# A change to a kernel

A Trainium2 kernel in raw Bass. Each change is traced through the code before it is run; then its result is given, and at the end why.

## The inputs

From the reference program:

~~~python
D_MODEL = 1024
BATCH = 1
SEQ = 512
DEPTH = 1
HEAD_DIM = 64
NSA_HEADS = 6
NSA_KV_HEADS = 2
NSA_GROUP = NSA_HEADS // NSA_KV_HEADS
CMP_BLOCK = 32
CMP_STRIDE = 16
CMP_HIDDEN = 256
SLC_BLOCK = 64
SLC_TOPN = 8
WIN = 512
NSA_QB = 64
FORCE_SCORE = 1e9
DIL_PAIRS = ((128, 1), (512, 4), (2048, 16))
DIL_HPG = 2
DIL_HEADS = DIL_HPG * len(DIL_PAIRS)
DIL_QB = 128
HG_HEADS = 4
HG_DIM = 64
HG_CHUNK = 64
LB_TINY = 1e-30
D_FF = 4 * D_MODEL
PLE_DIM = 256
EPS = 1e-6
NEG = -1e30
NSA_Q_W = NSA_HEADS * HEAD_DIM
NSA_KV_W = NSA_KV_HEADS * HEAD_DIM
DIL_W = DIL_HEADS * HEAD_DIM
HG_W = HG_HEADS * HG_DIM
IN_WIDTHS = (NSA_Q_W,) + (NSA_KV_W,) * 6 + (3 * NSA_HEADS,) + (DIL_W,) * 3 + (HG_W,) * 4
IN_TOTAL = sum(IN_WIDTHS)
MIX_W = NSA_Q_W + DIL_W + HG_W
kernel_name = 'hybrid_nsa_dilated_hgrn2_parallel'
_drawn_inputs = setup_inputs
def setup_inputs(seed: int = 0) -> dict:
    key = jax.random.key(seed)
    ks = jax.random.split(key, 18)
    f32 = jnp.float32
    def nrm(k, shape, fan_in):
        return jax.random.normal(k, shape, f32) * (fan_in ** -0.5)
    def gain(k, shape):
        return 1.0 + 0.05 * jax.random.normal(k, shape, f32)
    return {
        'x': jax.random.normal(ks[0], (BATCH, SEQ, D_MODEL), f32),
        'p': jax.random.normal(ks[1], (DEPTH, BATCH, SEQ, PLE_DIM), f32),
        'w_in': nrm(ks[2], (DEPTH, D_MODEL, IN_TOTAL), D_MODEL),
        'w_out': nrm(ks[3], (DEPTH, MIX_W, D_MODEL), MIX_W),
        'cmp_pos': 0.02 * jax.random.normal(ks[4], (DEPTH, 2, CMP_BLOCK, HEAD_DIM), f32),
        'cmp_w1': nrm(ks[5], (DEPTH, 2, CMP_BLOCK * HEAD_DIM, CMP_HIDDEN), CMP_BLOCK * HEAD_DIM),
        'cmp_w2': nrm(ks[6], (DEPTH, 2, CMP_HIDDEN, HEAD_DIM), CMP_HIDDEN),
        'hg_lb': 0.1 * jax.random.normal(ks[7], (DEPTH, HG_W), f32),
        'g_pre_mix': gain(ks[8], (DEPTH, D_MODEL)),
        'g_post_mix': gain(ks[9], (DEPTH, D_MODEL)),
        'g_pre_mlp': gain(ks[10], (DEPTH, D_MODEL)),
        'g_post_mlp': gain(ks[11], (DEPTH, D_MODEL)),
        'w_up': nrm(ks[12], (DEPTH, D_MODEL, D_FF), D_MODEL),
        'w_down': nrm(ks[13], (DEPTH, D_FF, D_MODEL), D_FF),
        'g_ple': gain(ks[14], (DEPTH, D_MODEL)),
        'w_ple_gate': nrm(ks[15], (DEPTH, D_MODEL, D_MODEL), D_MODEL),
        'w_ple_proj': nrm(ks[16], (DEPTH, PLE_DIM, D_MODEL), PLE_DIM),
    }
def setup_inputs(seed=0):
    import zlib
    import numpy as np
    out = dict(_drawn_inputs(seed))
    spreads = {}
    factors = {'cmp_pos': 6.727, 'g_ple': 23.925}
    for name, (base, spread) in spreads.items():
        noise = np.random.default_rng([zlib.crc32(name.encode()), seed]).standard_normal(out[name].shape)
        drawn = base * np.exp(spread * noise) if base else spread * noise
        out[name] = jnp.asarray(drawn.astype(out[name].dtype))
    for name, factor in factors.items():
        out[name] = (out[name] * factor).astype(out[name].dtype)
    return out
~~~

## The kernel

This version passes the check below. Parts that the changes do not touch are left out, as marked.

~~~python
import concourse.bass as bass
from concourse import mybir
from contextlib import ExitStack
import numpy as np
P = 128
SEQ, DM, DFF, PLE = 512, 1024, 4096, 256
TT = SEQ // P
KT = DM // P
HD = 64
NH, NKV, NG = 6, 2, 3
CB, CS, NC, NCP = 32, 16, 31, 32
DIL = 4
HGH = 4
MIX_ORDER = (0, 1, 2, 6, 7, 3, 4, 5)
PAN = 2048
EPS = 1e-6
NEG = -1e30
X_SPLIT = -40.0
LOG_TINY = float(np.log(1e-30))
N_IN = 18
G_PT = N_IN
G_PLE = G_PT + 1
G_OUT = G_PLE + 1
G_MLP = G_OUT + 4
EIGHTHS = 8
G_GATE = G_MLP + 4 * EIGHTHS
N_PANELS = G_GATE + 4
C_NQ, C_KC, C_KS, C_VS, C_KW, C_VW, C_GT = 0, 384, 640, 768, 896, 1024, 1152
C_DQ, C_DK, C_DV, C_HQ, C_HF, C_HI, C_HG = 1170, 1554, 1938, 2322, 2578, 2834, 3090
# ... lines 30 to 32 left out
TB_NSA = TB_D12 + 2 * 256
TB_CMP = TB_NSA + NH * SEQ
TB_RST = TB_CMP + NKV * TT * NG * NCP
TB_W = TB_RST + SEQ
LEVELS = (2, 4, 8, 16, 32, 64, 128)
HGC = 64
def slopes():
    n = 12
    s = (2.0 ** (-8.0 * np.arange(1, n + 1) / n)).reshape(-1, 4)
    return s[:, 2:].reshape(-1).astype(np.float32), s[:, :2].reshape(-1).astype(np.float32)
# ... lines 43 to 68 left out
def level_masks():
    s, q = np.arange(P)[:, None], np.arange(P)[None, :]
    m = [(s // L == q // L) & (q // (L // 2) == s // (L // 2) + 1) for L in LEVELS]
    return np.stack(m, 1).astype(np.int32)
def build(nc, xn, wst, gpre, gvec, gpost, pos, w2, ctab, lmask, eye, out):
    fp32, f32r, i32 = mybir.dt.float32, mybir.dt.float32r, mybir.dt.int32
    ALU, ACT, AX = mybir.AluOpType, mybir.ActivationFunctionType, mybir.AxisListType
    ctx = ExitStack()
    with ctx:
        def sb(name, shape, dt):
            return ctx.enter_context(nc.sbuf_tensor(name, shape, dt))
        def sem(name):
            return ctx.enter_context(nc.semaphore(name))
        raw = sb("raw", [P, 2, PAN], fp32)
        Whi = sb("Whi", [P, 2, PAN], f32r)
        Wlo = sb("Wlo", [P, 2, PAN], f32r)
# ... lines 85 to 88 left out
        AW = 26500
        arena = sb("arena", [P, AW], fp32)
        PB = [ctx.enter_context(nc.psum_tensor(f"bank{i}", [P, 512], fp32)) for i in range(8)]
        at = [0]
        def take(n):
            a = at[0]
            at[0] += n
            assert at[0] <= AW, at[0]
            return a
        def view(a, n):
            return arena[:, a:a + n]
        tab = view(take(TB_W), TB_W)
        aT = take(11 * SEQ)
        T = view(aT, 11 * SEQ).rearrange("p (j t) -> p j t", t=SEQ)
        Q0, KS, KW, DQ0, DK0 = 0, 3, 4, 5, 8
        V = view(take(5 * SEQ), 5 * SEQ).rearrange("p (v j e) -> p v j e", v=5, e=P)
        VS, VW, DV0 = 0, 1, 2
        HG = view(take(1024), 1024).rearrange("p (i c) -> p i c", i=TT)
# ... lines 107 to 112 left out
        CHN = view(take(512), 512).rearrange("p (b j) -> p b j", b=2)
        HQ = view(aX, 1024).rearrange("p (j t) -> p j t", j=2)
        HF = view(aX + 1024, 1024).rearrange("p (j t) -> p j t", j=2)
        HI = view(aX + 2048, 1024).rearrange("p (i c) -> p i c", i=TT)
        tA, tB, tC, tD = (view(aX + 3072 + 1024 * n, 1024) for n in range(4))
        AD = view(aX + 7168, 2048).rearrange("p (h i t) -> p h i t", h=HGH, i=TT)
        AO = view(aT + DQ0 * SEQ, 3072).rearrange("p (h b t) -> p h b t", h=HGH, t=P)
        PT = view(aX, 8192).rearrange("p (a b j t) -> p a b j t", a=2, b=2, j=TT)
        SR = view(aX + 8192, 4 * SEQ).rearrange("p (a n) -> p a n", a=4)
        PC = view(aX, 768)
        PCT = HG.rearrange("p i c -> p (i c)").rearrange("p (k t) -> p k t", k=NKV)
        DPT = view(aX, 2 * 768).rearrange("p (a b t) -> p a b t", a=2, t=P)
        DSR = view(aX + 1536, 3 * 768).rearrange("p (a n) -> p a n", a=3)
        XN = view(aX, 4096).rearrange("p (i n) -> p i n", i=TT)
# ... lines 127 to 129 left out
        KCV = view(aC, 1024).rearrange("p (b t) -> p b t", b=2)
        KD = view(aC + 1024, 1024).rearrange("p (b a u) -> p b a u", b=2, a=2)
        CT = view(aC, 1984).rearrange("p (b m k n) -> p b m k n", b=2, m=16, k=NKV)
        CA = view(aC + 2048, 1024).rearrange("p (b k u) -> p b k u", b=2, k=NKV)
        GS = view(aC, 1024)
        CHS = view(aC + 1024, 512)
        CHa = take(2 * 2 * 62)
        CH = view(CHa, 248).rearrange("p (b j n) -> p b j n", b=2, j=2)
        PR = view(TB_NSA, 4096).rearrange("p (i n) -> p i n", i=TT)
        assert TB_NSA + 4096 <= TB_W
        at[0] = TB_W
        H = view(take(4096), 4096).rearrange("p (i n) -> p i n", i=TT)
        Y = view(take(4096), 4096).rearrange("p (i n) -> p i n", i=TT)
        GB = view(take(2048), 2048).rearrange("p (a n) -> p a n", a=2)
# ... lines 144 to 170 left out
        raw_in = [sem("raw_in0"), sem("raw_in1")]
# ... lines 172 to 180 left out
        hi_done = sem("hi_done")
        lo_done = sem("lo_done")
# ... lines 183 to 208 left out
        hg_ev = sem("hg_ev")
# ... lines 210 to 223 left out
        cs_ev = sem("cs_ev")
        cs_exp = sem("cs_exp")
        cs_p = sem("cs_p")
        ct_mm = sem("ct_mm")
        ct_ev = sem("ct_ev")
        s_mm = sem("s_mm")
        s_ev = sem("s_ev")
        p_exp = sem("p_exp")
        p_done = sem("p_done")
        t_mm = sem("t_mm")
        t_ev = sem("t_ev")
        pv_done = sem("pv_done")
        ds_mm = sem("ds_mm")
        ds_ev = sem("ds_ev")
        dp_exp = sem("dp_exp")
        dp_done = sem("dp_done")
        dt_mm = sem("dt_mm")
        dt_ev = sem("dt_ev")
        dpv_done = sem("dpv_done")
        y_mm = sem("y_mm")
        y_ev = sem("y_ev")
        eps_set = sem("eps_set")
        y_sq = sem("y_sq")
        y_first = sem("y_first")
        y_gain = sem("y_gain")
# ... lines 249 to 270 left out
        def t_job(g, c, dst, scale=1.0):
            jobs.append((g, "T", c, P, None, dst, scale))
        def b_job(g, w, t, parts):
            jobs.append((g, "B", 0, w, t, parts, 1.0))
# ... lines 275 to 292 left out
        t_job(13, P, dv[0])
        t_job(14, 0, dv[1])
        for g in range(2):
            jobs.append((15, "X", 0, P, g, V[:, DV0 + 1 + g], 1.0))
        for j in range(2):
            t_job(15, j * P, T[:, DQ0 + j, :], -HD ** -0.5)
        t_job(16, 0, T[:, DQ0 + 2, :], -HD ** -0.5)
        t_job(16, P, T[:, DK0, :])
        for j in range(2):
            t_job(17, j * P, T[:, DK0 + 1 + j, :])
        panel_jobs = {g: [n for n, j in enumerate(jobs) if j[0] == g] for g in range(N_IN)}
        jobs_by = [sum(1 for j in jobs if j[0] <= g) for g in range(N_IN)]
        LEVEL_AT = {0: 4, 1: 6, 2: 8, 3: 9, 4: 10, 5: 11, 6: 12, 7: 13, 8: 14, 9: 15}
        steps = [("norm0",), ("scale0",), ("split", 1)]
        for g in range(N_IN):
            steps.append(("gemm", g))
            here = [lev for lev in LEVEL_AT if LEVEL_AT[lev] == g]
            if here:
                steps.append(("level_mm", here[0]))
            if g == 10:
                steps.append(("gates",))
            if g == 11:
                steps.append(("cmp_mlp",))
            if g == 15:
                steps.append(("hg_values",))
            if g == 16:
                steps.append(("cmp_scores",))
            if g == 3:
                steps.append(("cmp_im2col",))
            if g + 2 < G_PLE:
                steps.append(("split", g + 2))
            if g == 1:
                steps.append(("decay",))
            if g == 2:
# ... lines 327 to 330 left out
        PAIRS = (3, 5, 7, 9)
        def last_use(g):
            if g in PAIRS:
                return half_done, PAIRS.index(g) + 1
            if g < N_IN:
                return job_done, jobs_by[g]
            if g < G_OUT:
                return y_mm, 8
            if g < G_MLP:
                c = g - G_OUT
                return (half_done, 5 + c // 2) if c % 2 == 0 else (y_mm, 8 + 2 * c + 2)
            if g < G_GATE:
                q = g - G_MLP
                e, c = q // 4, q % 4
                return (up_mm, 4 * e + 2 * c + 2) if c < 2 else (dn_mm, 8 * e + 4 * (c - 2) + 4)
            c = g - G_GATE
            return (half_done, 7 + c // 2) if c % 2 == 0 else (gt_mm, 2 * c + 2)
        NLEV = 10
        HGB = (4, 5, 6, 7)
        rows = [(h, b, i) for h in range(NH) for b in range(2) for i in range(TT)]
        ROWB, TRB, OB = (0, 1, 2), (3, 4, 5), (6, 7)
        drows = [(r, hh) for r in range(DIL) for hh in range(2)]
        block = ctx.enter_context(nc.Block())
        @block.sync
        def _(sp):
            def load_panel(g):
                if g >= 2:
                    sp.wait_ge(lo_done, g - 1)
                sp.dma_start(raw[:, g % 2, :], wst[g]).then_inc(raw_in[g % 2], 16)
            for t in range(TT):
                sp.dma_start(XN[:, t, :], xn[t * P:(t + 1) * P, :]).then_inc(x_in[t], 16)
# ... lines 362 to 366 left out
            for g in range(2, G_OUT + 2):
                load_panel(g)
                if g == 5:
                    sp.wait_ge(kd_done, 1)
                    for b in range(2):
                        for par in range(2):
                            for k in range(NKV):
                                sp.dma_start(CA[par * HD:(par + 1) * HD, b, k, :],
                                             KD[k * HD:(k + 1) * HD, b, par, :]).then_inc(cmp_in, 16)
            sp.wait_ge(dpv_done, len(drows))
            sp.wait_ge(mix_lo, KT)
            sp.dma_start(H, xn.rearrange("(i p) n -> p i n", p=P)).then_inc(res_in, 16)
# ... lines 379 to 382 left out
            with sp.Fori(0, EIGHTHS // 2) as i:
                for c in range(8):
                    sp.wait_ge(lo_done, G_MLP + 2 + c - 1 + i * 8)
                    sp.dma_start(raw[:, (G_MLP + c) % 2, :],
                                 wst[bass.ds(G_MLP + 2 + c + i * 8, 1), :, :].rearrange("o p n -> (o p) n")
                                 ).then_inc(raw_in[(G_MLP + c) % 2], 16)
            for g in range(G_GATE + 2, N_PANELS):
                load_panel(g)
# ... lines 391 to 397 left out
        def _(pool):
            nc.gpsimd.memset(eps, EPS).then_inc(eps_set, 1)
            pool.dma_start(gvec_s[:, :, :], gvec).then_inc(small_in, 16)
            pool.dma_start(pos_s[:, :, :], pos).then_inc(small_in, 16)
            pool.dma_start(w2s, w2).then_inc(small_in, 16)
            pool.wait_ge(raw_in[0], 16)
            pool.dma_start(tab, ctab).then_inc(tab_in, 16)
            for u in (Uhi, Ulo):
                nc.gpsimd.memset(u[:, 3, 448:512].bitcast(fp32), 0.0).then_inc(z_done, 1)
            nc.gpsimd.memset(kcT, 0.0).then_inc(z_done, 1)
            nc.gpsimd.memset(vcR, 0.0).then_inc(z_done, 1)
            pool.wait_ge(job_evac, jobs_by[2])
            nc.gpsimd.tensor_copy(KD, KCV.rearrange("p b (u a) -> p b a u", a=2)).then_inc(kd_done, 1)
            pool.wait_ge(hg_k, 1)
            nc.gpsimd.memset(boff, 0.0).then_inc(off_seq, 1)
            done = 1
            bl = blk.rearrange("p (j c) -> p j c", j=2)
            for m, half in enumerate((1, 2, 4)):
                bo = boff[:, m * 16:(m + 1) * 16].rearrange("p (j c) -> p j c", j=2)
                for c0 in range(0, 8, 2 * half):
                    todo = [(c, bl[:, :, c], None if c == c0 + half - 1 else bo[:, :, c + 1])
                            for c in range(c0 + half - 1, c0 - 1, -1)]
                    todo += [(c, bl[:, :, c - 1], bo[:, :, c - 1]) for c in range(c0 + half + 1, c0 + 2 * half)]
                    for c, own, before in todo:
                        pool.wait_ge(off_seq, done)
                        if before is None:
                            nc.gpsimd.tensor_copy(bo[:, :, c], own).then_inc(off_seq, 1)
                        else:
                            nc.gpsimd.tensor_tensor(bo[:, :, c], own, before, ALU.add).then_inc(off_seq, 1)
                        done += 1
            pool.wait_ge(off_seq, done)
            nc.gpsimd.memset(warm, 0.0).then_inc(off_done, 1)
            pool.wait_ge(h_done, TT)
            nc.gpsimd.memset(Y, 0.0).then_inc(dn_ev, 1)
            for t in range(TT):
                pool.wait_ge(y_sq, 12 + t + 1)
                yv = Y[:, t, 512:1024]
                nc.gpsimd.tensor_tensor(yv, yv, GB[:, 1, 512:1024], ALU.mult).then_inc(y_gain2, 1)
        @block.scalar
        def _(act):
            seq = [0]
            def link(ins):
                seq[0] += 1
                ins.then_inc(act_seq, 1)
                act.wait_ge(act_seq, seq[0])
            def hi(g, count=None):
                act.wait_ge(raw_in[g % 2], 16 * (g // 2 + 1) if count is None else count)
                if count is None and g >= 2:
                    act.wait_ge(*last_use(g - 2))
                nc.scalar.activation(Whi[:, g % 2, :], raw[:, g % 2, :], ACT.Copy).then_inc(hi_done, 1)
            for step in steps:
                if step[0] == "norm0":
# ... lines 450 to 461 left out
                elif step[0] == "scale0":
                    act.wait_ge(gain_in, 16)
                    act.wait_ge(raw_in[0], 16)
                    for m in range(2):
                        nc.scalar.activation(Whi[:, 0, m * 1024:(m + 1) * 1024], raw[:, 0, m * 1024:(m + 1) * 1024],
                                             ACT.Copy).then_inc((w_hi, hi_done)[m], 1)
                        for k in range(4 * m, 4 * m + 4):
                            act.wait_ge(x_turned, k + 1)
# ... lines 470 to 473 left out
                elif step[0] == "gemm":
                    for n in panel_jobs[step[1]]:
# ... lines 476 to 480 left out
                        if kind == "B":
                            for a, (c, cw, part) in enumerate(dst):
# ... lines 483 to 485 left out
                                ins = nc.scalar.activation(part, piece, ACT.Copy)
                            ins.then_inc(job_evac, 1)
                            continue
                        if kind == "H":
                            src = src[0:2 * NC, 0:256]
                        elif kind == "X":
                            src = src.rearrange("p (r e) -> p r e", e=P)
                        nc.scalar.activation(dst, src, ACT.Copy, scale=scale).then_inc(job_evac, 1)
                elif step[0] == "decay":
                    act.wait_ge(hx, 1)
# ... lines 496 to 504 left out
                elif step[0] == "level_start":
                    for lev in (1, 2):
                        act.wait_ge(arg_done, lev)
                        nc.scalar.activation(tA, tA, ACT.Exp).then_inc(dec_done, 1)
                elif step[0] == "level" and step[1] < 9:
                    act.wait_ge(arg_done, step[1] + 1)
                    nc.scalar.activation(tA, tA, ACT.Exp).then_inc(dec_done, 1)
                elif step[0] == "cmp_im2col":
                    act.wait_ge(ct_done, 1)
                    nc.scalar.activation(Uhi[:, :, :].rearrange("p a t -> p (a t)")[:, 0:1984],
                                         view(aC, 1984), ACT.Copy).then_inc(ct_hi, 1)
                elif step[0] == "gates":
                    act.wait_ge(job_evac, jobs_by[10])
# ... lines 518 to 521 left out
                elif step[0] == "cmp_mlp":
                    act.wait_ge(chT_mm, 1)
                    nc.scalar.activation(view(CHa, 248), PB[7][:, 0:248], ACT.Copy).then_inc(chT_ev, 1)
                elif step[0] == "hg_values":
                    for a in range(2):
                        act.wait_ge(hgo_mm, a + 1)
                        nc.scalar.activation(tA[:, a * 512:(a + 1) * 512], PB[HGB[a]][:, :], ACT.Copy).then_inc(hgo_ev, 1)
                    act.wait_ge(hx, 4)
                    nc.scalar.activation(hgs, hgs, ACT.Sqrt).then_inc(hy, 1)
                elif step[0] == "hg_mix":
                    for j in range(2):
                        act.wait_ge(mixT_mm, j + 1)
                        nc.scalar.activation(Xhi[:, 6 + j, :], PB[HGB[2 + j]][:, :], ACT.Copy).then_inc(mix_hi, 1)
                elif step[0] == "cmp_scores":
                    act.wait_ge(cs_ev, 1)
                    nc.scalar.activation(PC, PC, ACT.Exp, scale=-1.0).then_inc(cs_exp, 1)
                elif step[0] == "cmp_turn":
                    for k in range(NKV):
                        act.wait_ge(ct_mm, k + 1)
                        nc.scalar.activation(PCT[0:96, k, :], PB[4 + k][0:96, :], ACT.Copy).then_inc(ct_ev, 1)
                elif step[0] == "nsa":
                    def t_copy(n):
                        h, b, i = rows[n]
                        act.wait_ge(t_mm, n + 1)
                        if i == 0 and b == 0 and h >= 2:
                            act.wait_ge(pv_done, h - 1)
                        nc.scalar.activation(PT[:, h % 2, b, 0:i + 1, i * P:(i + 1) * P],
                                             PB[TRB[n % 3]][:, 0:(i + 1) * P].rearrange("p (j t) -> p j t", t=P),
                                             ACT.Copy).then_inc(t_ev, 1)
                    def mix_evac(j):
                        act.wait_ge(pv_done, 2 * j + 2)
                        nc.scalar.activation(Xhi[:, j, :], PB[OB[j % 2]][:, :], ACT.Copy).then_inc(mix_hi, 1)
                    for n in range(len(rows) + 3):
                        if n < len(rows):
                            w = (rows[n][2] + 1) * P
                            act.wait_ge(s_ev, n + 1)
                            nc.scalar.activation(SR[:, n % 4, 0:w], SR[:, n % 4, 0:w], ACT.Exp,
                                                 bias=mneg[:, n:n + 1], scale=-1.0,
                                                 accum_out=den[:, n:n + 1]).then_inc(p_exp, 1)
                        if 3 <= n < len(rows) + 3:
                            t_copy(n - 3)
                        if n == 24:
                            hi(G_PLE)
                        if n >= 27 and (n - 27) % 16 == 0:
                            mix_evac((n - 27) // 16)
                elif step[0] == "dil":
                    def dt_copy(n):
                        if n >= 2:
                            act.wait_ge(dpv_done, n - 1)
                        act.wait_ge(dt_mm, n + 1)
                        nc.scalar.activation(DPT[:, n % 2, 0:4, :], PB[3][:, :].rearrange("p (j t) -> p j t", t=P),
                                             ACT.Copy).then_inc(dt_ev, 1)
                        nc.scalar.activation(DPT[:, n % 2, 4:6, :], PB[4][:, 0:256].rearrange("p (j t) -> p j t", t=P),
                                             ACT.Copy).then_inc(dt_ev, 1)
                    for n in range(len(drows) + 2):
                        if n < len(drows):
# ... lines 578 to 585 left out
                        if n >= len(drows):
                            hi(G_OUT + n - len(drows))
                    act.wait_ge(dpv_done, len(drows))
                    for g in range(3):
                        nc.scalar.activation(Xhi[:, 3 + g, :].rearrange("p (i r) -> p i r", r=DIL),
                                             PB[5 + g][:, :].rearrange("p (r i) -> p i r", r=DIL),
                                             ACT.Copy).then_inc(mix_hi, 1)
            def y_half(a, nh, t):
                if a == 0:
                    act.wait_ge(y_mm, 8 + 4 * nh + t + 1)
                    return PB[4 * nh + t][:, :]
                act.wait_ge(dn_ev, 1 + 8 * (EIGHTHS - 1) + 4 * nh + t + 1)
                return Y[:, t, nh * 512:(nh + 1) * 512]
            def first_halves(a):
                for t in range(TT):
                    src = y_half(a, 0, t)
                    if a:
                        act.wait_ge(y_sq, 4 + t + 1)
                    nc.scalar.activation(squares[:, t % 2, :], src, ACT.Square,
                                         accum_out=ss_a[:, 4 * a + t:4 * a + t + 1]).then_inc(y_sq, 1)
                    act.wait_ge(y_sq, 8 * a + t + 1)
# ... lines 607 to 637 left out
            def mlp_turn(i, last):
                for e in range(2):
                    for c in range(4):
                        if c < 2:
                            for f in range(2 * c, 2 * c + 2):
# ... lines 643 to 646 left out
                                act.wait_ge(up_sq, i * 8 + u + 1)
                                nc.scalar.activation(Uhi[:, f, :], usq[:, f % 2, :], ACT.Copy).then_inc(up_hi, 1)
                        if last and e == 1 and c == 3:
                            continue
# ... lines 651 to 673 left out
        def _(dve):
            seq = [0]
            def link(ins):
                seq[0] += 1
                ins.then_inc(dve_seq, 1)
                dve.wait_ge(dve_seq, seq[0])
            def lo(g, count=None):
                dve.wait_ge(hi_done, g + 1 if count is None else count)
                nc.vector.tensor_tensor(Wlo[:, g % 2, :], raw[:, g % 2, :], Whi[:, g % 2, :].bitcast(fp32),
                                        ALU.subtract).then_inc(lo_done, 1)
            V2 = nc.vector
            def level_args(lev):
# ... lines 686 to 688 left out
                if lev <= 6:
                    L = LEVELS[lev - 1]
# ... lines 691 to 708 left out
            def level_products(lev):
                dve.wait_ge(dec_done, lev)
                if lev > 1:
                    dve.wait_ge(hg_mm, 4 * lev)
                link(V2.tensor_tensor(tC, HQ.rearrange("p j t -> p (j t)"), tA, ALU.mult))
                V2.tensor_tensor(tD, HF.rearrange("p j t -> p (j t)"), tA, ALU.mult).then_inc(qk_done, 1)
            for step in steps:
# ... lines 716 to 764 left out
                elif step[0] == "level_mm":
                    lev = step[1]
                    for h in range(HGH):
# ... lines 768 to 774 left out
                        elif lev <= 7:
                            dve.wait_ge(hg_ev, 4 * (lev - 1) + h + 1)
                            V2.copy_predicated(AD[:, h], masks[:, lev - 1, :].unsqueeze(1).broadcast_to([P, TT, P]),
                                               pb3).then_inc(hg_ev, 1)
                        elif lev == 8:
                            V2.tensor_copy(AO[:, h, 0:2, :], pb3[:, 0:2, :]).then_inc(hg_ev, 1)
                        else:
                            V2.tensor_copy(AO[:, h, 2:6, :], pb3).then_inc(hg_ev, 1)
                elif step[0] == "cmp_im2col":
                    dve.wait_ge(cmp_in, 8 * 16)
                    last = None
                    for b in range(2):
                        for k in range(NKV):
                            for mh in range(2):
# ... lines 789 to 791 left out
                                if b == 1 and k == 1 and mh == 1:
                                    ins.then_inc(ct_done, 1)
                    dve.wait_ge(ct_hi, 1)
                    dve.wait_ge(ct_done, 1)
                    V2.tensor_tensor(Ulo[:, :, :].rearrange("p a t -> p (a t)")[:, 0:1984], view(aC, 1984),
                                     Uhi[:, :, :].rearrange("p a t -> p (a t)")[:, 0:1984].bitcast(fp32),
                                     ALU.subtract).then_inc(ct_lo, 1)
                elif step[0] == "gates":
                    chn, hg = CHN[0:2 * NC, :, :].rearrange("p b j -> p (b j)"), HG.rearrange("p i c -> p (i c)")
# ... lines 801 to 822 left out
                elif step[0] == "hg_mix":
                    for j in range(2):
                        dve.wait_ge(mix_hi, j + 1)
                        V2.tensor_tensor(Xlo[:, 6 + j, :], PB[HGB[2 + j]][:, :], Xhi[:, 6 + j, :].bitcast(fp32),
                                         ALU.subtract).then_inc(mix_lo, 1)
                elif step[0] == "cmp_scores":
                    dve.wait_ge(gate_sig, 3)
# ... lines 830 to 834 left out
                    link(V2.tensor_scalar(cst, cst, 1e25, None, ALU.min))
                    V2.tensor_tensor(pc3, pc3, cst.unsqueeze(2).broadcast_to([P, 24, NCP]), ALU.subtract).then_inc(cs_ev, 1)
                    dve.wait_ge(cs_exp, 1)
                    link(V2.tensor_reduce(csum, pc3, AX.X, ALU.add))
# ... lines 839 to 845 left out
                elif step[0] == "nsa":
                    gv = gates.rearrange("p (i h b) -> p i h b", h=NH, b=3)
                    def normalise(n):
                        h, b, i = rows[n]
                        w = (i + 1) * P
                        dve.wait_ge(p_exp, n + 1)
                        link(V2.reciprocal(rden[:, n:n + 1], den[:, n:n + 1]))
                        V2.tensor_scalar(SR[:, n % 4, 0:w], SR[:, n % 4, 0:w], rden[:, n:n + 1],
                                         gv[:, i, h, 1 + b:2 + b], ALU.mult, ALU.mult).then_inc(p_done, 1)
                    def mix_lo_part(j):
                        dve.wait_ge(mix_hi, 2 + j + 1)
                        V2.tensor_tensor(Xlo[:, j, :], PB[OB[j % 2]][:, :], Xhi[:, j, :].bitcast(fp32),
                                         ALU.subtract).then_inc(mix_lo, 1)
                    for n in range(len(rows) + 3):
                        if n < len(rows):
                            h, b, i = rows[n]
                            w = (i + 1) * P
                            dve.wait_ge(s_mm, n + 1)
                            if n >= 4:
                                dve.wait_ge(t_mm, n - 3)
                            V2.tensor_tensor_reduce(out=SR[:, n % 4, 0:w], in0=ntab[:, h, SEQ - w:SEQ],
                                                    in1=PB[ROWB[n % 3]][:, 0:w], scale=1.0, scalar=3e38,
                                                    op0=ALU.add, op1=ALU.min,
                                                    accum_out=mneg[:, n:n + 1]).then_inc(s_ev, 1)
                        if 1 <= n < len(rows) + 1:
                            normalise(n - 1)
                        if n == 25:
                            lo(G_PLE)
                        if n >= 27 and (n - 27) % 16 == 0:
                            mix_lo_part((n - 27) // 16)
                elif step[0] == "dil":
                    def normalise(n):
                        dve.wait_ge(dp_exp, n + 1)
                        link(V2.reciprocal(rden[:, 48 + n:49 + n], den[:, 48 + n:49 + n]))
                        V2.tensor_scalar(DSR[:, n % 3, :], DSR[:, n % 3, :], rden[:, 48 + n:49 + n], None,
                                         ALU.mult).then_inc(dp_done, 1)
                    for n in range(len(drows) + 1):
                        if n < len(drows):
                            r, hh = drows[n]
                            dve.wait_ge(ds_mm, n + 1)
                            if n >= 3:
                                dve.wait_ge(dt_mm, n - 2)
                            link(V2.tensor_tensor_reduce(out=DSR[:, n % 3, 0:SEQ], in0=d0tab[:, hh, 3 - r:3 - r + SEQ],
                                                         in1=PB[0][:, :],
                                                         scale=1.0, scalar=3e38, op0=ALU.add, op1=ALU.min,
                                                         accum_out=st[:, 32 + n:33 + n]))
                            link(V2.tensor_tensor_reduce(out=DSR[:, n % 3, SEQ:768], in0=d12tab[:, hh, :],
                                                         in1=PB[1][:, 0:256],
                                                         scale=1.0, scalar=3e38, op0=ALU.add, op1=ALU.min,
                                                         accum_out=st[:, 40 + n:41 + n]))
                            V2.tensor_tensor(mneg[:, 48 + n:49 + n], st[:, 32 + n:33 + n], st[:, 40 + n:41 + n],
                                             ALU.min).then_inc(ds_ev, 1)
                        if n >= 1:
                            normalise(n - 1)
                        if n == 1:
                            mix_lo_part(2)
                        if n < len(drows):
                            dve.wait_ge(y_mm, n + 1)
                            V2.tensor_copy(PR[:, n % TT, (n // TT) * 512:(n // TT + 1) * 512], PB[2][:, :]).then_inc(y_ev, 1)
                    lo(G_OUT)
                    lo(G_OUT + 1)
                    for g in range(3):
                        dve.wait_ge(mix_hi, 5 + g + 1)
                        V2.tensor_tensor(Xlo[:, 3 + g, :].rearrange("p (i r) -> p i r", r=DIL),
                                         PB[5 + g][:, :].rearrange("p (r i) -> p i r", r=DIL),
                                         Xhi[:, 3 + g, :].bitcast(fp32).rearrange("p (i r) -> p i r", r=DIL),
                                         ALU.subtract).then_inc(mix_lo, 1)
            def first_halves(a):
                if a == 0:
                    dve.wait_ge(res_in, 48)
                for t in range(TT):
                    dve.wait_ge(y_sq, 8 * a + t + 1)
                    V2.tensor_tensor(Y[:, t, 0:512], PB[t][:, :] if a == 0 else Y[:, t, 0:512], GB[:, a, 0:512],
                                     ALU.mult).then_inc(y_gain, 1)
                V2.tensor_scalar(bias_a[:, TT * a:TT * a + TT], ss_a[:, TT * a:TT * a + TT], 1.0 / DM, EPS,
                                 ALU.mult, ALU.add).then_inc(y_first, 1)
            def last_add(t):
                yv = Y[:, t, 512:1024]
                dve.wait_ge(dn_mm, 8 * EIGHTHS - 4 + t + 1)
                dve.wait_ge(dn_ev, 8 * (EIGHTHS - 1) + 1)
                V2.tensor_tensor(yv, yv, PB[4 + t][:, :], ALU.add).then_inc(dn_ev, 1)
            def post_norm(a):
# ... lines 928 to 949 left out
                for k in range(KT):
                    dve.wait_ge(x_hi, KT * a + k + 1)
                    V2.scalar_tensor_tensor(out=Xlo[:, k, :], in0=PB[k][:, :], scalar=gvec_s[:, a, k:k + 1],
                                            in1=Xhi[:, k, :].bitcast(fp32), op0=ALU.mult,
                                            op1=ALU.subtract).then_inc(x_lo, 1)
            for g in range(G_OUT + 2, G_OUT + 4):
                lo(g)
# ... lines 957 to 960 left out
            def mlp_turn(i, last):
                for e in range(2):
                    for c in range(4):
                        if c < 2:
                            for f in range(2 * c, 2 * c + 2):
# ... lines 966 to 973 left out
                                V2.tensor_tensor(Ulo[:, f, :], usq[:, f % 2, :], Uhi[:, f, :].bitcast(fp32),
                                                 ALU.subtract).then_inc(up_lo, 1)
                        elif not (last and e == 1 and c == 3):
                            nh = c - 2
# ... lines 978 to 1003 left out
        def _(pe):
            mm = nc.tensor.matmul
            def three(out_ap, w, x, start, stop):
                mm(out_ap, w[0], x[0], start=start, stop=False)
                mm(out_ap, w[0], x[1], start=False, stop=False)
                return mm(out_ap, w[1], x[0], start=False, stop=stop)
            def W(g, a, b):
                return Whi[:, g % 2, a:b], Wlo[:, g % 2, a:b]
            def X(k, sl):
                return Xhi[:, k, sl], Xlo[:, k, sl]
            def d_scores(n):
                r, hh = drows[n]
                if n == 0:
                    pe.wait_ge(s_ev, len(rows))
                else:
                    pe.wait_ge(ds_ev, n)
                p = slice(hh * HD, (hh + 1) * HD)
                mm(PB[0][:, :], T[p, DQ0, r:SEQ:DIL], T[p, DK0, :], start=True, stop=True)
                for g in range(1, 3):
                    last = mm(PB[1][:, (g - 1) * P:g * P],
                              T[p, DQ0 + g, r:SEQ:DIL], T[p, DK0 + g, r:SEQ:DIL], start=True, stop=True)
                last.then_inc(ds_mm, 1)
            for step in steps:
# ... lines 1027 to 1034 left out
                elif step[0] == "gemm":
                    g = step[1]
                    if g:
                        pe.wait_ge(lo_done, g + 1)
                    mine = panel_jobs[g]
                    second = g - 1 in PAIRS
                    if g in PAIRS or second:
                        mine = panel_jobs[g if second else g + 1]
                    if g == 0:
                        for k in range(KT):
                            pe.wait_ge(hn_lo, max(k + 1, 2))
                            if k % 4 == 0:
                                pe.wait_ge(*((w_lo, 1) if k == 0 else (lo_done, 1)))
                            for n in mine:
                                c = jobs[n][2]
# ... lines 1050 to 1086 left out
                elif step[0] == "level_mm":
                    lev = step[1]
                    if lev == 0:
                        pe.wait_ge(hg_k, 1)
                        Qs, Ks = HQ, HF
                    else:
                        pe.wait_ge(qk_done, lev)
                        Qs = tC.rearrange("p (j t) -> p j t", j=2)
                        Ks = tD.rearrange("p (j t) -> p j t", j=2)
                    for h in range(HGH):
                        j, r = h // 2, slice((h % 2) * HD, (h % 2 + 1) * HD)
                        bank = PB[HGB[h]]
                        if lev:
                            pe.wait_ge(hg_ev, 4 * (lev - 1) + h + 1)
                        if lev == 6:
                            pe.wait_ge(c2_ev, 4)
                        if lev <= 7:
                            for i in range(TT):
                                last = mm(bank[:, i * P:(i + 1) * P], Ks[r, j, i * P:(i + 1) * P], Qs[r, j, i * P:(i + 1) * P],
                                          start=True, stop=True)
                        elif lev == 8:
                            for b, s in enumerate((0, 2)):
                                last = mm(bank[:, b * P:(b + 1) * P], Ks[r, j, s * P:(s + 1) * P],
                                          Qs[r, j, (s + 1) * P:(s + 2) * P], start=True, stop=True)
                        else:
                            for s in range(2):
                                last = mm(bank[:, s * 256:(s + 1) * 256], Ks[r, j, s * P:(s + 1) * P], Qs[r, j, 256:512],
                                          start=True, stop=True)
                        last.then_inc(hg_mm, 1)
                elif step[0] == "cmp_mlp":
                    pe.wait_ge(ch_done, 1)
                    pe.wait_ge(small_in, 48)
                    pe.wait_ge(eye_in, 16)
                    pe.wait_ge(hg_ev, 4 * 6)
                    for b in range(2):
                        for j in range(2):
                            last = nc.tensor.transpose(PB[7][:, (2 * b + j) * 62:(2 * b + j + 1) * 62],
                                                       CHN[0:2 * NC, b, j * P:(j + 1) * P], ident[0:2 * NC, 0:2 * NC])
                    last.then_inc(chT_mm, 1)
                    pe.wait_ge(chT_ev, 1)
                    for k in range(NKV):
                        for j in range(2):
                            mm(PB[4][k * HD:(k + 1) * HD, 0:NC], w2s[:, 0, j, :], CH[:, 0, j, k * NC:(k + 1) * NC],
                               start=(j == 0), stop=(j == 1))
                    for g in range(NG):
                        for k in range(NKV):
# ... lines 1133 to 1136 left out
                elif step[0] == "hg_values":
                    pe.wait_ge(hg_ev, 4 * NLEV)
                    pe.wait_ge(job_evac, jobs_by[4])
                    OFF = {(0, 1): 0, (2, 3): 1, (0, 2): 2, (0, 3): 3, (1, 2): 4, (1, 3): 5}
# ... lines 1141 to 1175 left out
                elif step[0] == "nsa":
                    def transposes(n):
                        h, b, i = rows[n]
                        pe.wait_ge(p_done, n + 1)
                        if n in (1, 2):
                            pe.wait_ge(ct_ev, n)
                        if n >= 3:
                            pe.wait_ge(t_ev, n - 2)
                        for j in range(i + 1):
                            last = nc.tensor.transpose(PB[TRB[n % 3]][:, j * P:(j + 1) * P],
                                                       SR[:, n % 4, j * P:(j + 1) * P], ident)
                        last.then_inc(t_mm, 1)
                    PIECES = [[None], [(0, 0)], [(0, 1)], [(0, 2), (0, 3)], [(1, 0)], [(1, 1)], [(1, 2), (1, 3)]]
                    def values(h, piece):
                        k, g, half = h // NG, h % NG, h % 2
                        j2 = h // 2
                        if piece == 0:
                            pe.wait_ge(t_ev, 8 * h + 8)
                            pe.wait_ge(mix_lo, 2)
                            if half == 0 and j2 >= 2:
                                pe.wait_ge(mix_lo, 2 + j2 - 1)
                        o = PB[OB[j2 % 2]][half * HD:(half + 1) * HD, :]
                        for what in PIECES[piece]:
                            if what is None:
                                mm(o, vcR[32 * g:32 * g + NCP, k, :], PCT[32 * g:32 * g + NCP, k, :], start=True, stop=False)
                                continue
                            b, s = what
                            last = mm(o[:, s * P:SEQ], V[:, (VS, VW)[b], s, k * HD:(k + 1) * HD],
                                      PT[:, h % 2, b, s, s * P:SEQ], start=False, stop=(b == 1 and s == TT - 1))
                        if piece == len(PIECES) - 1:
                            last.then_inc(pv_done, 1)
                    for n in range(len(rows) + 11):
                        if n < len(rows):
                            h, b, i = rows[n]
                            k, g = h // NG, h % NG
                            if n < 3:
                                pe.wait_ge(job_evac, len(jobs) - 2 + n)
                            else:
                                pe.wait_ge(s_ev, n - 2)
# ... lines 1215 to 1223 left out
                elif step[0] == "dil":
                    def product(n):
                        t, c = n % TT, (n // TT) * 512
                        pe.wait_ge(lo_done, G_PLE + 1)
                        if n:
                            pe.wait_ge(y_ev, n)
                        for k in range(2):
                            last = three(PB[2][:, :], W(G_PT, k * SEQ + t * P, k * SEQ + (t + 1) * P),
                                         W(G_PLE, k * DM + c, k * DM + c + 512), k == 0, k == 1)
                        last.then_inc(y_mm, 1)
                    def transposes(n):
                        pe.wait_ge(dp_done, n + 1)
                        if n == 0:
                            pe.wait_ge(t_ev, len(rows))
                        if n >= 1:
                            pe.wait_ge(dt_ev, 2 * n)
                        for j in range(6):
                            bank = PB[3 + j // 4]
                            last = nc.tensor.transpose(bank[:, (j % 4) * P:(j % 4 + 1) * P],
                                                       DSR[:, n % 3, j * P:(j + 1) * P], ident)
                        last.then_inc(dt_mm, 1)
                    def values(n):
                        r, hh = drows[n]
                        pe.wait_ge(dt_ev, 2 * n + 2)
                        if n == 0:
                            pe.wait_ge(mix_lo, 5)
                        c = slice(hh * HD, (hh + 1) * HD)
                        for s in range(TT):
                            mm(PB[5][c, r * P:(r + 1) * P], V[:, DV0, s, c], DPT[:, n % 2, s, :], start=(s == 0), stop=(s == TT - 1))
                        for g in range(1, 3):
                            last = mm(PB[5 + g][c, r * P:(r + 1) * P], V[:, DV0 + g, r, c], DPT[:, n % 2, 3 + g, :],
                                      start=True, stop=True)
                        last.then_inc(dpv_done, 1)
                    for n in range(len(drows) + 3):
                        if n < len(drows):
                            if n:
                                d_scores(n)
                            product(n)
                        if 2 <= n < len(drows) + 2:
                            transposes(n - 2)
                        if n >= 3:
                            values(n - 3)
            pe.wait_ge(y_ev, 8)
            for c in range(4):
                g = G_OUT + c
                nh, kh = c // 2, c % 2
                pe.wait_ge(mix_lo, KT if kh else 5)
                pe.wait_ge(lo_done, g + 1)
                for t in range(TT):
                    for k in range(4):
                        last = three(PB[4 * nh + t][:, :], X(MIX_ORDER[4 * kh + k], slice(t * P, (t + 1) * P)),
                                     W(g, k * 512, (k + 1) * 512), kh == 0 and k == 0, kh == 1 and k == 3)
                    if kh == 1:
                        last.then_inc(y_mm, 1)
                if kh == 0:
                    last.then_inc(half_done, 1)
            def turn_h(a):
                pe.wait_ge(y_gain, 8 * a + 4)
                for t in range(TT):
                    if a == 0:
                        pe.wait_ge(diag_done, t + 1)
                    else:
# ... lines 1286 to 1296 left out
            with pe.Fori(0, EIGHTHS // 2) as i:
                for e in range(2):
                    up0 = 0 if e == 0 else 4
                    for c in range(2):
                        g = G_MLP + 4 * e + c
                        pe.wait_ge(lo_done, i * 8 + g + 1)
                        for f in range(2 * c, 2 * c + 2):
                            if e == 1:
# ... lines 1305 to 1311 left out
                    for nh in range(2):
                        g = G_MLP + 4 * e + 2 + nh
                        b0 = 4 if (nh == 0) == (e == 0) else 0
                        pe.wait_ge(lo_done, i * 8 + g + 1)
                        if nh == 1:
                            pe.wait_ge(up_lo, i * 8 + 4 * e + 4)
# ... lines 1318 to 1331 left out
            for c in range(4):
                g = G_GATE + c
                nh, kh = c // 2, c % 2
                pe.wait_ge(lo_done, g + 1)
                for t in range(TT):
                    for k in range(4):
# ... lines 1338 to 1347 left out
    def cols(g, parts):
        v = out[g].reshape(P, KT, 256)
        o = 0
        for c, n in parts:
            v[:, :, o:o + n] = w_in[:, c:c + n].reshape(KT, P, n).transpose(1, 0, 2)
            o += n
    def block(g, w):
        out[g] = w.reshape(4, P, 512).transpose(1, 0, 2).reshape(P, PAN)
# ... lines 1356 to 1358 left out
    def pair(g, parts):
        o = 0
        for c, n in parts:
            for m in range(2):
                out[g + m].reshape(P, 4, 512)[:, :, o:o + n] = \
                    w_in[m * 512:(m + 1) * 512, c:c + n].reshape(4, P, n).transpose(1, 0, 2)
            o += n
# ... lines 1366 to 1391 left out
def kernel(**inputs):
# ... lines 1393 to 1414 left out
    for name in arrays:
        arrays[name] = _np.ascontiguousarray(arrays[name])
        args.append(nc.dram_tensor(name, arrays[name].shape, _mybir.dt.from_np(arrays[name].dtype),
                                   kind="ExternalInput").ap())
    args.append(nc.dram_tensor("out", (SEQ, DM), _mybir.dt.float32, kind="ExternalOutput").ap())
# ... lines 1420 to 1423 left out
~~~

## The check

Each version is built for the chip and then run in the instruction-level simulator with its race detector on. The run must end, and the outputs must be finite and agree with the reference within bounds. A version can fail by a data race, a semaphore race, a deadlock, NaN or inf, wrong values, a read of memory that it has not written, or a refusal by the build. The simulator fills memory that was never written with NaN and refuses most reads of bytes that still belong to an earlier tile.

## Change 1, to the kernel above

~~~diff
--- before.py
+++ after.py
@@ -302,7 +302,7 @@
             t_job(17, j * P, T[:, DK0 + 1 + j, :])
         panel_jobs = {g: [n for n, j in enumerate(jobs) if j[0] == g] for g in range(N_IN)}
         jobs_by = [sum(1 for j in jobs if j[0] <= g) for g in range(N_IN)]
-        LEVEL_AT = {0: 4, 1: 6, 2: 8, 3: 9, 4: 10, 5: 11, 6: 12, 7: 13, 8: 14, 9: 15}
+        LEVEL_AT = {0: 4, 1: 6, 2: 7, 3: 8, 4: 10, 5: 11, 6: 12, 7: 13, 8: 14, 9: 15}
         steps = [("norm0",), ("scale0",), ("split", 1)]
         for g in range(N_IN):
             steps.append(("gemm", g))
@@ -311,7 +311,7 @@
                 steps.append(("level_mm", here[0]))
             if g == 10:
                 steps.append(("gates",))
-            if g == 11:
+            if g == 12:
                 steps.append(("cmp_mlp",))
             if g == 15:
                 steps.append(("hg_values",))
@@ -427,6 +427,9 @@
                         done += 1
             pool.wait_ge(off_seq, done)
             nc.gpsimd.memset(warm, 0.0).then_inc(off_done, 1)
+            pool.wait_ge(hi_done, G_PLE + 1)
+            nc.gpsimd.tensor_tensor(Wlo[:, G_PLE % 2, :], raw[:, G_PLE % 2, :], Whi[:, G_PLE % 2, :].bitcast(fp32),
+                                    ALU.subtract).then_inc(lo_done, 1)
             pool.wait_ge(h_done, TT)
             nc.gpsimd.memset(Y, 0.0).then_inc(dn_ev, 1)
             for t in range(TT):
@@ -561,7 +564,13 @@
                         if 3 <= n < len(rows) + 3:
                             t_copy(n - 3)
                         if n == 24:
-                            hi(G_PLE)
+                            act.wait_ge(raw_in[G_PLE % 2], 16 * (G_PLE // 2 + 1))
+                            act.wait_ge(*last_use(G_PLE - 2))
+                        if 24 <= n < 28:
+                            q = slice((n - 24) * 512, (n - 23) * 512)
+                            ins = nc.scalar.activation(Whi[:, G_PLE % 2, q], raw[:, G_PLE % 2, q], ACT.Copy)
+                            if n == 27:
+                                ins.then_inc(hi_done, 1)
                         if n >= 27 and (n - 27) % 16 == 0:
                             mix_evac((n - 27) // 16)
                 elif step[0] == "dil":
@@ -869,8 +878,6 @@
                                                     accum_out=mneg[:, n:n + 1]).then_inc(s_ev, 1)
                         if 1 <= n < len(rows) + 1:
                             normalise(n - 1)
-                        if n == 25:
-                            lo(G_PLE)
                         if n >= 27 and (n - 27) % 16 == 0:
                             mix_lo_part((n - 27) // 16)
                 elif step[0] == "dil":
@@ -897,11 +904,11 @@
                                              ALU.min).then_inc(ds_ev, 1)
                         if n >= 1:
                             normalise(n - 1)
-                        if n == 1:
-                            mix_lo_part(2)
-                        if n < len(drows):
-                            dve.wait_ge(y_mm, n + 1)
-                            V2.tensor_copy(PR[:, n % TT, (n // TT) * 512:(n // TT + 1) * 512], PB[2][:, :]).then_inc(y_ev, 1)
+                            if n == 1:
+                                mix_lo_part(2)
+                            m = n - 1
+                            dve.wait_ge(y_mm, m + 1)
+                            V2.tensor_copy(PR[:, m % TT, (m // TT) * 512:(m // TT + 1) * 512], PB[2][:, :]).then_inc(y_ev, 1)
                     lo(G_OUT)
                     lo(G_OUT + 1)
                     for g in range(3):
@@ -1098,7 +1105,7 @@
                         bank = PB[HGB[h]]
                         if lev:
                             pe.wait_ge(hg_ev, 4 * (lev - 1) + h + 1)
-                        if lev == 6:
+                        if lev == 7:
                             pe.wait_ge(c2_ev, 4)
                         if lev <= 7:
                             for i in range(TT):
@@ -1117,7 +1124,7 @@
                     pe.wait_ge(ch_done, 1)
                     pe.wait_ge(small_in, 48)
                     pe.wait_ge(eye_in, 16)
-                    pe.wait_ge(hg_ev, 4 * 6)
+                    pe.wait_ge(hg_ev, 4 * 7)
                     for b in range(2):
                         for j in range(2):
                             last = nc.tensor.transpose(PB[7][:, (2 * b + j) * 62:(2 * b + j + 1) * 62],
@@ -1258,18 +1265,20 @@
                         if n < len(drows):
                             if n:
                                 d_scores(n)
-                            product(n)
+                        if 1 <= n <= len(drows):
+                            product(n - 1)
+                        if n >= 3:
+                            values(n - 3)
                         if 2 <= n < len(drows) + 2:
                             transposes(n - 2)
-                        if n >= 3:
-                            values(n - 3)
-            pe.wait_ge(y_ev, 8)
             for c in range(4):
                 g = G_OUT + c
                 nh, kh = c // 2, c % 2
                 pe.wait_ge(mix_lo, KT if kh else 5)
                 pe.wait_ge(lo_done, g + 1)
                 for t in range(TT):
+                    if c == 0 and t == 2:
+                        pe.wait_ge(y_ev, 8)
                     for k in range(4):
                         last = three(PB[4 * nh + t][:, :], X(MIX_ORDER[4 * kh + k], slice(t * P, (t + 1) * P)),
                                      W(g, k * 512, (k + 1) * 512), kh == 0 and k == 0, kh == 1 and k == 3)
~~~

### Trace

1. The hunks in order.
 - `LEVEL_AT`: level 2 moves from panel 8 to 7, level 3 from 9 to 8. Touches banks `HGB` = 4..7, `hg_mm`, `hg_ev`, `qk_done`.
 - `cmp_mlp` moves from g 11 to 12. Touches PB[4], PB[5] and PB[7], `chT_mm`, `c2_ev`.
 - Pool gains `tensor_tensor` on `raw`, `Whi`, `Wlo` slot 19 % 2 = 1, with `lo_done` +1.
 - ACT splits `hi(G_PLE)` into four 512-column pieces at n = 24..27, with one `hi_done` at 27.
 - DVE loses `lo(G_PLE)` at n = 25.
 - DVE `dil`: the `PR` copy lags by one row (m = n-1). Touches PB[2], `y_mm`, `y_ev`.
 - PE: the `c2_ev` wait moves to level 7, and the `cmp_mlp` wait becomes `hg_ev` 28.
 - PE `dil`: `product(n - 1)`, values before transposes, and `y_ev` 8 waited at c = 0, t = 2.

2. Level 2 at panel 7 falls inside the pair (7, 8), whose partial sums stay in PSUM between the panels. Does it share a bank? The bank choice of the gemm is left out. Level matmuls write only `PB[HGB[h]]`, banks 4..7. The earlier schedule put level 3 at panel 9, inside pair (9, 10), so a level inside a pair is not a new form, though pair 7's banks cannot be confirmed. The placement of the `level` steps (lines 327 to 330) is also left out. The printed requirements include `qk_done, lev` on PE and `hg_mm, 4 * lev` on DVE. The order of levels 0, 1, 2, ... is kept, at panels 4, 6, 7, 8, 10, 11, 12. No fault is visible in the printed lines.

3. Does `cmp_mlp` collide with a level in banks 4..7? At g = 12 the list holds gemm 12, `level_mm` 6, `cmp_mlp`. PE issues level 6 after `hg_ev` 4*5+h+1, i.e. 21..24. It then waits `hg_ev` 28, met when DVE has evacuated levels 0..6, four increments each. So PB[7] and PB[4] are free for the transposes and products. Level 7 at g = 13 waits `hg_ev` 25..28 and `c2_ev` 4, so it follows the compression evacuation. Level 6 needs no `c2_ev`, because the compression products now come later. The count 4 * 7 closes this.

4. Can the move make a cycle? ACT reaches `cmp_mlp` after gemm 12's evacuations and waits `chT_mm` 1. PE needs level 6, hence `qk_done` 6, hence `dec_done` 6, which ACT issues in step ("level", 5), wherever the hidden lines put it. If that follows level 4 or 5 it precedes g = 12. Panel 13 is split at g = 11, so gemm 13 does not need the split 14 that stands behind `cmp_mlp`. The readers of `kcT` and `vcR` start at `cmp_scores` (g = 16) and later. No cycle appears.

5. The Pool instruction: are its operands legal? Both inputs and the output are SBUF tensors, two 32-bit inputs with a subtract; `Wlo` is f32r, as in the DVE form. Pool touches no PSUM here. Who writes `Whi[:, 1]`? ACT pieces at n = 24, 25, 26, 27 cover columns 0:512, 512:1024, 1024:1536, 1536:2048 = 2048 in all. Only the last increments `hi_done`. The Trainium skill's TensorE page says ScalarE's queue is strict FIFO, and its PSUM page that an engine-attached update fires at completion. The same idiom stands in the "B" jobs, where `ins.then_inc(job_evac, 1)` follows several activations. `hi_done` counts 0..18 = 19 earlier increments, so G_PLE+1 = 20 is the piece at 27.

6. Does Pool overwrite `Wlo[:, 1]` while PE still reads panel 17? ACT at n = 24 waits `last_use(17)`, which is `job_done, jobs_by[17]`. Pool waits for the later `hi_done`, so the order carries over. `raw[:, 1]` holds panel 19 by ACT's wait on `raw_in[1]` at 16 * 10. Its overwrite by panel 21 waits `lo_done` 20.

7. `lo_done` now has two writers: can Pool's increment stand in for DVE's `lo(18)`? Panel 18 is split at g = 16, before `nsa` on DVE. ACT at n = 24 first waits `s_ev` 25, incremented by a DVE instruction behind `lo(18)`. So 19 increments precede Pool's, which is number 20. Can DVE's `lo(20)` come before Pool's? `lo(20)` stands behind DVE's `y_mm` 8 wait, and PE increments `y_mm` only after `pe.wait_ge(lo_done, G_PLE + 1)` = 20. Hence 21 is DVE's alone. `load_panel(20)` waits 19 and `load_panel(21)` waits 20; both have one possible meeting.

8. Pool's place: the wait on `hi_done` 20 stands before `h_done`. ACT issues the pieces in `nsa`, and `h_done` belongs to the post norm after it. Nothing that ACT needs up to n = 27 comes from Pool after `off_done`.

9. The `dil` loops by hand.
 - n = 0: PE issues nothing; DVE waits `ds_mm` 1, gives `ds_ev` 1. `d_scores(0)` is in the left-out `nsa` tail, as `if n: d_scores(n)` implies.
 - n = 1: PE `d_scores(1)` on `ds_ev` 1, `product(0)` on `lo_done` 20. DVE gives `ds_ev` 2, `dp_done` 1, `mix_lo` 5, waits `y_mm` 1, gives `y_ev` 1.
 - n = 2: PE waits `ds_ev` 2, `y_ev` 1, then `transposes(0)` on `dp_done` 1.
 - n = 5: PE waits `ds_ev` 5, `y_ev` 4; `values(2)` and `transposes(3)` both wait `dt_ev` 6. DVE at 5 needs `dt_mm` 3, from PE trip 4, and `y_mm` 5, from PE trip 5.
 - n = 8: PE `product(7)` on `y_ev` 7 (DVE trip 7); DVE trip 8 waits `y_mm` 8, gives `y_ev` 8.
 - PE trips 9 and 10 finish `transposes(7)` and `values(7)`.

10. Does the swap of values and transposes add a wait? `values(n-3)` needs 2(n-3)+2 = 2n-4, and `transposes(n-2)` needs 2(n-2) = 2n-4: equal. `values(0)` also waits `mix_lo` 5, from DVE trip 1, which needs `mix_hi` 5 from ACT (lines partly left out). DVE blocks there before `ds_ev` 3, while `dt_mm` 2 belongs to PE trip 3, so this evacuation should not depend on `transposes(1)`. The `DPT` slot is guarded by `dpv_done, n - 1`.

11. `hi(G_OUT)` on ACT at n = 8 waits `y_mm` 8, now from PE trip 8. To get there PE needs `dt_ev` 10 (row 4), copied earlier than ACT's last two trips. No cycle.

12. PE writes PB[0] and PB[1] before the `y_ev` 8 wait. Are DVE's score reads over? `transposes(7)` waited `dp_done` 8, behind DVE's `ds_ev` 8. Besides, `lo_done` 21 is waited before t = 0, and DVE issues `lo(20)` behind `y_ev` 8, so PB[2] is free too. PB[3] follows `dt_ev` 16.

13. `PR` overlaps `ntab`, whose last reader gives `s_ev` 48; PE waits for that in `d_scores(0)`, and DVE waits `ds_mm` 1 before it writes `PR`. `PB[2]`: `product(n)` waits `y_ev, n`, and row scores there ended by `s_ev` 48 before `d_scores`. `lo(21)` rewrites `Wlo[:, 1]` only after `hi_done` 22, which follows `y_mm` 8.

14. No fault is established. The riskiest new access is Pool's write of `Wlo[:, 1]` with its shared `lo_done`. It is closed by `act.wait_ge(*last_use(G_PLE - 2))` and `pe.wait_ge(lo_done, G_PLE + 1)`. What stays open is the hidden gemm bank choice and the placement of the `level` steps. The forecast is that the version passes.

Verdict before the run: it passes the check (chance of passing: 84 in 100).

### Result

The version passed the check.

## Why change 1 passed

A near version deadlocked:

~~~text
DeadlockException: Deadlock detected!
simulate(): machine quiescent with 16 timeline(s) still parked — deadlock:
  core 0 I-111: parked on SemWait { wait: SyncWait { sync_type: semaphore, id: 148, ant_name: Some("mix_lo"), wait_mode: sem_ge_imm, wait_value: Some(8), wait_reg: None }, receive_overhead_ns: 0 }
  core 0 I-1901: parked on SemWait { wait: SyncWait { sync_type: semaphore, id: 114, ant_name: Some("hi_done"), wait_mode: sem_ge_imm, wait_value: Some(22), wait_reg: None }, receive_overhead_ns: 7 }
[cut]
~~~

From that version to this one:

~~~diff
--- before.py
+++ after.py
@@ -234,5 +234,4 @@
         t_ev = sem("t_ev")
         pv_done = sem("pv_done")
-        ple_hi = sem("ple_hi")
         ds_mm = sem("ds_mm")
         ds_ev = sem("ds_ev")
@@ -429,5 +428,5 @@
             pool.wait_ge(off_seq, done)
             nc.gpsimd.memset(warm, 0.0).then_inc(off_done, 1)
-            pool.wait_ge(ple_hi, 4)
+            pool.wait_ge(hi_done, G_PLE + 1)
             nc.gpsimd.tensor_tensor(Wlo[:, G_PLE % 2, :], raw[:, G_PLE % 2, :], Whi[:, G_PLE % 2, :].bitcast(fp32),
                                     ALU.subtract).then_inc(lo_done, 1)
@@ -570,5 +569,7 @@
                         if 24 <= n < 28:
                             q = slice((n - 24) * 512, (n - 23) * 512)
-                            nc.scalar.activation(Whi[:, G_PLE % 2, q], raw[:, G_PLE % 2, q], ACT.Copy).then_inc(ple_hi, 1)
+                            ins = nc.scalar.activation(Whi[:, G_PLE % 2, q], raw[:, G_PLE % 2, q], ACT.Copy)
+                            if n == 27:
+                                ins.then_inc(hi_done, 1)
                         if n >= 27 and (n - 27) % 16 == 0:
                             mix_evac((n - 27) // 16)
~~~

The easiest place to break was the count of `hi_done`, which every `lo(g)` reads as `g + 1`. Panels 0 to 18 give 19 increments, so panel 19 must add one. `if n == 27: ins.then_inc(hi_done, 1)` does so after the fourth piece, and Pool's wait on `G_PLE + 1` = 20 meets exactly that increment.

The near version counted the four pieces on `ple_hi`, leaving `hi_done` one short. Panels 20 and 21 then raised it only to 21. `lo(G_OUT)`, which waits for 21, passed on panel 21's increment; `lo(G_OUT + 1)` needs 22. This is the message's wait on `hi_done` 22 (I-1901, likely DVE). DVE issues the last three `mix_lo` increments behind it, so `mix_lo` stays at 5. The parked `mix_lo` 8 (I-111) is likely `sp.wait_ge(mix_lo, KT)`. The printed sync loop ends at panel 21 before that wait, so panel 22, whose `hi` would bring the missing increment, is likely loaded only after it; those lines are left out.

The deciding rule comes from the code: one increment of `hi_done` per panel, in panel order. The other new write, Pool's `lo_done`, keeps the same numbering, because PE waits for 20 before any `y_mm` that DVE needs ahead of `lo(G_OUT)`.

The trace in hindsight. The forecast was right. Step 5 decided it: four pieces, one `hi_done`, 19 earlier increments, the piece at 27 making 20. Step 7 closed the matching count for `lo_done`. Steps 2 and 4 rested on left-out lines for the gemm banks and the `level` steps; steps 9, 10 and 11 partly on the hidden `nsa` tail and ACT's hidden `dil` lines. The pass settles these doubts for the simulator only; behaviour on the chip was not run. The trace did not say what a missing `hi_done` increment would do to `lo(G_OUT + 1)`, which the near version's run shows.

To carry over. When a panel's split is moved to another engine or cut into pieces, count the shared semaphore again: each panel must still add exactly one, since every later wait is numbered by panel.
